# A change to a kernel

A Trainium2 kernel in Tile for eight cores. Each change is traced through the code before it is run; then its result is given, and at the end why.

## The inputs

From the reference program:

~~~python
D_MODEL = 1024
BATCH = 1
SEQ = 256
DEPTH = 2
HEAD_DIM = 64
HEADS_PER_GROUP = D_MODEL // (2 * HEAD_DIM)
ATTN_GROUPS = ((128, 1), (512, 4), (2048, 16))
N_GROUPS = len(ATTN_GROUPS)
N_ATTN_HEADS = N_GROUPS * HEADS_PER_GROUP
GROUP_WIDTH = HEADS_PER_GROUP * HEAD_DIM
ATTN_OUT = GROUP_WIDTH
BLOCK = 128
REL_BUCKETS = 32
REL_MAX_DIST = 2048
NEG = -1e30
SSM_WIDTH = D_MODEL // 2
SSM_GROUP = 16
SSM_GROUPS = SSM_WIDTH // SSM_GROUP
SSM_STATE = 64
DT_MIN = 1e-3
DT_MAX = 1e-1
D_FF = 2816
QKV_COLS = 3 * N_GROUPS * GROUP_WIDTH
IN_COLS = QKV_COLS + SSM_WIDTH + 2 * D_MODEL
N_MOD = 9
EPS = 1e-6
kernel_name = "hybrid_dilated_attn_s5_macaron_adaln"
~~~

The reference program's inputs, by name, type and shape, before any split over the cores:

~~~text
x: bfloat16 [1, 256, 1024]
c: bfloat16 [1, 1024]
w_ada: bfloat16 [2, 1024, 9216]
b_ada: bfloat16 [2, 9216]
norm_ffn1: bfloat16 [2, 1024]
w_ffn1_in: bfloat16 [2, 1024, 5632]
w_ffn1_out: bfloat16 [2, 2816, 1024]
norm_mix: bfloat16 [2, 1024]
w_in: bfloat16 [2, 1024, 7168]
rel_bias: bfloat16 [32, 24]
lam_re: bfloat16 [2, 32, 64]
lam_im: bfloat16 [2, 32, 64]
log_dt: bfloat16 [2, 32]
b_re: bfloat16 [2, 32, 64, 16]
b_im: bfloat16 [2, 32, 64, 16]
c_re: bfloat16 [2, 32, 16, 64]
c_im: bfloat16 [2, 32, 16, 64]
d_skip: bfloat16 [2, 32, 16]
w_glu: bfloat16 [2, 512, 2048]
w_attn_proj: bfloat16 [2, 512, 1024]
w_out: bfloat16 [2, 1024, 1024]
norm_ffn2: bfloat16 [2, 1024]
w_ffn2_in: bfloat16 [2, 1024, 5632]
w_ffn2_out: bfloat16 [2, 2816, 1024]
final_norm: bfloat16 [1024]
~~~

## The kernel

This version passes the check below. Parts that the changes do not touch are left out, as marked.

~~~python
import ml_dtypes
import numpy as np
import concourse.tile as tile
from concourse import bass, mybir
AF = mybir.ActivationFunctionType
ALU = mybir.AluOpType
AX = mybir.AxisListType
BF = mybir.dt.bfloat16
F16 = mybir.dt.float16
F32 = mybir.dt.float32
I32 = mybir.dt.int32
P = 128
HC = 130
D = 1024
DEPTH = 2
FF = 352
EPS = 1e-6
NEG = -1e30
GROUPS = ((128, 1), (512, 4), (2048, 16))
W8 = ("core_a", "core_b", "hbm")
TWO_PI = 6.283185
MAGIC = 12582912.0
# ... lines 23 to 43 left out
def _t5_bucket(dist):
    max_exact = 16
    d = np.maximum(dist, max_exact).astype(np.float32)
    large = max_exact + (np.log(d / max_exact) / np.log(2048 / max_exact) * (32 - max_exact)).astype(np.int32)
    large = np.minimum(large, 31)
    return np.where(dist < max_exact, dist, large).astype(np.int32)
def _bias_consts():
    onehot = np.zeros((32, 2, 7, 64), np.float32)
    mask = np.full((3, 2, 7, 64), NEG, np.float32)
    for off in range(2):
        for di in range(7):
            for n in range(63):
                d = 4 * (31 - n) - (di - 3) + 128 * off
                if d < 0:
                    continue
                onehot[_t5_bucket(np.array(d)), off, di, n] = 1.0
                for g, (window, dil) in enumerate(GROUPS):
                    if d % dil == 0 and d // dil <= window // dil:
                        mask[g, off, di, n] = 0.0
    full = np.concatenate([onehot, mask], 0).transpose(0, 2, 1, 3) if False else np.concatenate([onehot, mask], 0)
    return full.reshape(35, 896).astype(ml_dtypes.bfloat16)
class Recorder:
    LAT = {"PE": 0.2, "ACT": 0.16, "DVE": 0.13, "POOL": 0.1, "SP": 2.0}
    def __init__(self, nc):
        self.nc = nc
        self.ops, self.acc, self.tiles = [], {}, {}
        self.free, self.chan, self.slots = {}, 0.0, {}
        self.fill = None
        self.cut = True
        self.tail = 0.0
        self.glue = False
    class Op:
        pass
    def tile(self, t, key, bufs, warm=None):
        ap = t[:]
        self.tiles[ap.tensor.name] = dict(key=key, bufs=bufs, left=0, live=False, end=0.0, warm=warm)
        return t
    @staticmethod
    def region(ap):
        a = [list(x) for x in ap.ap]
        off = ap.offset
        row = a[0][0] or 1
        if not isinstance(off, int):
            return (0, 1 << 30, 0, 1 << 30)
        ext = sum(abs(s) * (n - 1) for s, n in a[1:]) + 1
        if ap.dtype == F32 or ap.dtype == I32:
            sz = 4
        else:
            sz = 2
        return (off // row, off // row + a[0][1], (off % row) * sz, (off % row + ext) * sz)
    def add(self, eng, fn, writes, reads, dur, lat=None, chan=0.0, fifo=False, merge=None):
        last = self.ops[-1] if self.ops else None
        if last is not None and not self.cut and last.eng == eng and ((merge is not None and last.merge == merge) or self.glue):
            op = last
            op.fns.append(fn)
            op.dur += dur
        else:
            op = Recorder.Op()
            op.idx, op.eng, op.fns, op.dur, op.chan, op.merge = len(self.ops), eng, [fn], dur, chan, merge
            op.lat = self.LAT[eng] if lat is None else lat
            op.deps, op.tiles, op.fifo, op.done, op.tail = set(), set(), fifo, None, self.tail
            self.ops.append(op)
        self.cut = False
        for aps, w in ((reads, False), (writes, True)):
            for ap in aps:
                nm = ap.tensor.name
                ti = self.tiles.get(nm)
                if ti is not None and nm not in op.tiles:
                    op.tiles.add(nm)
                    ti["left"] += 1
                psum = ti is not None and ti["key"] == "psum"
                reg = self.region(ap)
                lst = self.acc.setdefault(nm, [])
                for o, r, ow in lst:
                    if o is op:
                        continue
                    hit = r[0] < reg[1] and reg[0] < r[1] and r[2] < reg[3] and reg[2] < r[3]
                    if (psum and (w or ow or o.eng != op.eng)) or (hit and (w or ow)):
                        op.deps.add(o)
                lst.append((op, reg, w))
        return op
    def proxy(self, eng, real, queue=False):
        rec = self
        class E:
            def __getattr__(_, name):
                def call(*args, **kw):
                    rec.call(eng, real, name, args, kw)
                return call
        return E()
    @staticmethod
    def is_ap(v):
        return hasattr(v, "tensor") and hasattr(v, "ap") and hasattr(v, "dtype")
    def call(self, eng, real, name, args, kw):
        fn = lambda: getattr(real, name)(*args, **kw)
        if name == "dma_start":
            o, i = kw["out"], kw["in_"]
            nbytes = 2 * int(np.prod(o.shape))
            if eng == "SP":
                self.add("SP", fn, [o], [i], max(0.38, nbytes / 300e3), lat=2.0, fifo=True)
            else:
                self.add(eng, fn, [o], [i], 0.45, lat=2.0)
            return
        aps = [a for a in args if self.is_ap(a)]
        writes = [aps[0]]
        reads = aps[1:]
        for k, v in kw.items():
            if self.is_ap(v):
                (writes if k == "accum_out" else reads).append(v)
        n = max(int(np.prod(a.shape[1:])) for a in aps)
        small = all(a.dtype in (BF, F16) for a in aps)
        merge = None
        if eng == "PE":
            cols = int(np.prod(aps[0].shape[1:]))
            f32 = any(a.dtype == F32 for a in aps[1:])
            dur = max(cols, 64) * (4 if f32 else 1) * 0.00043 + 0.002
            merge = aps[0].tensor.name
        elif eng == "DVE":
            dur = (60 + (n / 2 if small else n)) * 0.00104
        elif eng == "ACT":
            dur = 0.1 + n * 0.00071
        else:
            dur = (0.3 if "scalar" in name else 0.2) + n * 0.0016
        self.add(eng, fn, writes, reads, dur, merge=merge)
    def flush(self, fixed=False, ahead=0.12, spare=3):
        ops = [o for o in self.ops if o.done is None]
        succ = {o: [] for o in ops}
        for o in ops:
            for d in o.deps:
                if d in succ:
                    succ[d].append(o)
        lastq = None
        for o in ops:
            o.prev = None
            if o.fifo:
                o.prev, lastq = lastq, o
        for o in reversed(ops):
            o.rank = o.tail + o.dur + max([s.rank + o.lat + o.chan for s in succ[o]], default=0.0)
        todo = {e: [] for e in ("PE", "ACT", "DVE", "POOL", "SP")}
        need = {o: sum(d in succ for d in o.deps) for o in ops}
        for o in ops:
            if need[o] == 0:
                todo[o.eng].append(o)
        order = {}
        for o in ops:
            for nm in sorted(o.tiles):
                ti = self.tiles[nm]
                if not ti["live"] and nm not in order.setdefault(ti["key"], []):
                    order[ti["key"]].append(nm)
        def earliest(o):
            t = self.free.get(o.eng, 0.0)
            if o.prev is not None:
                if o.prev.done is None:
                    return None
            for d in o.deps:
                lat = d.lat
                if d.eng == o.eng and d.chan == 0 and d.lat < 1:
                    lat = 0.0 if o.eng == "PE" else 0.12
                t = max(t, d.done + lat)
            wants = {}
            for nm in o.tiles:
                ti = self.tiles[nm]
                if ti["live"]:
                    continue
                wants.setdefault(ti["key"], []).append(nm)
            for key, nms in wants.items():
                bufs = self.tiles[nms[0]]["bufs"]
                sl = self.slots.setdefault(key, [0.0] * bufs)
                if len(sl) < len(nms):
                    return None
                inorder = order[key][0] in nms
                if not inorder and len(sl) - len(nms) < min(spare, bufs - 1 if bufs > 1 else 1):
                    return None
                t = max(t, sorted(sl)[len(nms) - 1])
            return t
        left = len(ops)
        fixed_iter = iter(ops)
        result = []
        while left:
            best = None
            if fixed:
                o = next(fixed_iter)
                best = (earliest(o), o)
                assert best[0] is not None
            else:
                cand = {}
                for e, lst in todo.items():
                    for o in lst:
                        t = earliest(o)
                        if t is not None:
                            cand.setdefault(e, []).append((t, o))
                if not cand:
                    raise RuntimeError("no schedulable instruction")
                e = min(cand, key=lambda e: min(t for t, _ in cand[e]))
                t0 = min(t for t, _ in cand[e])
                best = min(((t, o) for t, o in cand[e] if t <= t0 + ahead), key=lambda x: (-x[1].rank, x[1].idx))
            t, o = best
            if o in todo[o.eng]:
                todo[o.eng].remove(o)
            o.start = t
            o.gap = t - self.free.get(o.eng, 0.0)
            end = t + o.dur
            self.free[o.eng] = end
            if o.chan:
                self.chan = max(end, self.chan) + o.chan
                o.done = self.chan
            else:
                o.done = end
            for nm in o.tiles:
                ti = self.tiles[nm]
                if not ti["live"]:
                    ti["live"] = True
                    ti["first"] = o
                    sl = self.slots.setdefault(ti["key"], [0.0] * ti["bufs"])
                    sl.remove(min(sl))
                    if nm in order.get(ti["key"], []):
                        order[ti["key"]].remove(nm)
                ti["left"] -= 1
                ti["end"] = max(ti["end"], o.done + min(o.lat, 0.3))
                if ti["left"] == 0 and ti["key"] is not None:
                    self.slots[ti["key"]].append(ti["end"])
            for s in succ[o]:
                need[s] -= 1
                if need[s] == 0 and not fixed:
                    todo[s.eng].append(s)
            result.append(o)
            left -= 1
        result.sort(key=lambda o: (o.start, o.idx))
        if fixed:
            result = ops
        for o in result:
            if o.eng == "PE" and self.fill is not None and o.gap > 0.4:
                self.fill(o)
            for fn in o.fns:
                fn()
        self.cut = True
        return max(self.free.values())
def kernel(tc, ins, outs):
    nc = tc.nc
    out = outs[0]
    pid = nc.sync.partition_id()
    gpid = nc.gpsimd.partition_id()
    rec = Recorder(nc)
    V, S, G, T = rec.proxy("DVE", nc.vector), rec.proxy("ACT", nc.scalar), rec.proxy("POOL", nc.gpsimd), rec.proxy("PE", nc.tensor)
    Q = rec.proxy("SP", nc.sync)
# ... lines 288 to 296 left out
    with tc.sbuf_pool(name="wts", bufs=1) as wp, \
# ... lines 298 to 302 left out
         tc.tile_pool(name="dram", bufs=1, space=bass.MemoryType.DRAM) as dp:
        def mm(name, shape=(P, 512), dt=F32):
            t = pm.tile(list(shape), dt, name=name, tag="mm")
            n = int(np.prod(shape[1:]))
            warm = t if shape[0] == P and dt == F32 and n >= P else None
            return rec.tile(t, "psum", 8, warm)
        sm = mm
        def work(name, shape, dt=F32, bufs=None):
            nb = bufs or 2
            return rec.tile(kp.tile(list(shape), dt, name=name, tag=name, bufs=nb), "w_" + name, nb)
        def warm_fill(o):
            for nm in o.tiles:
                ti = rec.tiles[nm]
                if ti["warm"] is not None and ti["first"] is o:
                    t = ti["warm"]
                    ps = t[:]
                    if len(ps.shape) == 3:
                        ps = ps.rearrange("p a b -> p (a b)")
                    elif len(ps.shape) == 4:
                        ps = ps.rearrange("p a b c -> p (a b c)")
                    if o.merge != nm:
                        continue
                    for _ in range(int(min(o.gap, 4.0) * 0.4 / 0.054)):
                        nc.tensor.matmul(ps[:, 0:P], identb, pack[:, 0:P], start=True, stop=True)
        order_cm = tc.manual_schedule()
        order_cm.__enter__()
        prep_cm = tc.sbuf_pool(name="prep", bufs=1)
        tp = prep_cm.__enter__()
        warm = cp.tile([P, 1], F32, name="warm")
        V.memset(warm[:], 0.0)
        crow = cp.tile([P, 1], BF, name="crow")
        S.dma_start(out=crow[:], in_=ins["c"][:, :].rearrange("o p -> p o"))
        pack = cp.tile([P, 321], BF, name="pack")
        S.dma_start(out=pack[:], in_=c_pack[:, :])
        lamrows = tp.tile([8, P], BF, name="lamrows")
        S.dma_start(out=lamrows[0:4, :], in_=ins["lam_re"].rearrange("l (q g) p -> (l q) (g p)", g=2))
        S.dma_start(out=lamrows[4:8, :], in_=ins["lam_im"].rearrange("l (q g) p -> (l q) (g p)", g=2))
        ldt = tp.tile([4, 2, 1], BF, name="ldt")
        S.dma_start(out=ldt[:], in_=ins["log_dt"].rearrange("l (q g) -> (l q) g", g=2).unsqueeze(2))
        xin = cp.tile([P, 2, P], BF, name="xin")
        S.dma_start(out=xin[:], in_=ins["x"][0].rearrange("(h t) d -> t h d", h=2))
        S.activation(warm[:], warm[:], AF.Tanh)
        identb, flipb, iot = pack[:, 0:128], pack[:, 128:256], pack[:, 256:321]
        identf = cp.tile([P, P], F32, name="identf")
        identh = cp.tile([P, P], F16, name="identh")
        halfn = cp.tile([P, 1], F32, name="halfn")
        V.memset(halfn[:], -0.5 / D)
        nat = tp.tile([P, 4, 2, 4, 2, 16], BF, name="nat")
        V.memset(nat[:], 0.0)
        ca = cp.tile([P, 4, 2, 8, 32], BF, name="ca")
        V.memset(ca[:], 0.0)
        V.tensor_copy(identf[:], identb)
        V.tensor_copy(identh[:], identb)
        badarows = cp.tile([18, P], BF, name="badarows")
        normrows = cp.tile([6, P], BF, name="normrows")
        for i, nm in enumerate(("norm_ffn1", "norm_mix", "norm_ffn2")):
            G.dma_start(out=normrows[2 * i:2 * i + 2, :], in_=ins[nm][:, :])
        rbsel = cp.tile([35, 3], BF, name="rbsel")
        V.tensor_copy(rbsel[32:35, :], identb[32:35, 32:35])
# ... lines 362 to 365 left out
        oh = tp.tile([35, 896], BF, name="oh")
        G.dma_start(out=oh[:], in_=c_onehot[:, :])
        dsk = tp.tile([4, 1, 32], BF, name="dsk")
        G.dma_start(out=dsk[:], in_=ins["d_skip"].rearrange("l (q g) c -> (l q) (g c)", g=2).unsqueeze(1))
        bin_ = tp.tile([P, 2, 4, 16], BF, name="bin")
        for ri, nm in enumerate(("b_re", "b_im")):
            G.dma_start(out=bin_[:, ri], in_=ins[nm].rearrange("l (q g) p c -> (g p) (l q) c", g=2))
        craw = tp.tile([P, 2, 64], BF, name="craw")
        for ri, nm in enumerate(("c_re", "c_im")):
            G.dma_start(out=craw[:, ri], in_=ins[nm].rearrange("l g c p -> (l g c) p"))
        sgn = cp.tile([P, 1], F32, name="sgn")
        cactf = cp.tile([P, 1], F32, name="cactf")
        cact = cp.tile([P, 2], BF, name="cact")
        S.activation(sgn[:], crow[:], AF.Tanh, scale=0.5)
        V.tensor_scalar(sgn[:], sgn[:], 0.5, 0.5, op0=ALU.mult, op1=ALU.add)
        V.tensor_tensor(cactf[:], sgn[:], crow[:], op=ALU.mult)
        V.tensor_copy(cact[:, 0:1], cactf[:])
        V.tensor_tensor(cact[:, 1:2], cactf[:], cact[:, 0:1], op=ALU.subtract)
        modown = [cp.tile([P, 9], F32, name=f"modown{l}") for l in range(2)]
        bada = cp.tile([P, 18], F32, name="bada")
        normv = cp.tile([P, 6], F32, name="normv")
        def tr_rows(dst, src, n, name):
            pt = sm(name, (P, n), BF)
            T.transpose(pt[:, :n], src, identb[0:n, 0:n])
            V.tensor_copy(dst, pt[:, :n])
        def ada_load(l, m):
            wt = ap_.tile([P, D], BF, name="adaw", tag="adaw")
            rec.tile(wt, "adaw", 5)
            for q in range(2):
                Q.dma_start(out=wt[:, q * 512:(q + 1) * 512], in_=ins["w_ada"][l, :, m * D + q * 512:m * D + (q + 1) * 512])
            return wt
        class Ada:
            def __init__(self, l, m0, m1):
                self.l, self.m0, self.m1 = l, m0, m1
                n = m1 - m0
                self.send = ep.tile([P, n, 8], F32, name=f"adas{l}_{m0}")
                self.recv = ep.tile([P, 8, n], F32, name=f"adar{l}_{m0}")
                self.w = {}
            def load(self, ms):
                for m in ms:
                    self.w[m] = ada_load(self.l, m)
            def mul(self, ms):
                for m in ms:
                    ps = sm("adap", (P, 8, 2))
                    for e in range(8):
                        T.matmul(ps[:, e, :], self.w[m][:, e * P:(e + 1) * P], cact[:], start=True, stop=True)
                    V.reduce_sum(self.send[:, m - self.m0, :], ps[:], axis=AX.X)
            def trigger(self, cc):
                exchange(cc, self.recv[:], self.send[:], rearrange="R p m S -> S p R m")
            def finish(self):
                l, m0, m1 = self.l, self.m0, self.m1
                V.reduce_sum(modown[l][:, m0:m1], self.recv[:].rearrange("p r m -> p m r"), axis=AX.X)
                V.tensor_tensor(modown[l][:, m0:m1], modown[l][:, m0:m1], bada[:, l * 9 + m0:l * 9 + m1], op=ALU.add)
                for i in range(m0 // 3, m1 // 3):
                    make_mod(l, i)
        def load_ffn_in(l, i):
            t = wp.tile([P, 8, 2, FF], BF, name=f"w1_{l}_{i}", tag="w1", bufs=3)
            rec.tile(t, "w1", 3)
            w = ins["w_ffn1_in" if i == 0 else "w_ffn2_in"]
            for k in range(8):
                Q.dma_start(
                    out=t[:, k, :, :],
                    in_=w[l, k * P:(k + 1) * P, :].rearrange("p (t c) -> p t c", t=2)[:, :, bass.ds(pid * FF, FF)],
                )
            return t
        def load_ffn_out(l, i):
            t = wp.tile([P, 3, D], BF, name=f"w2_{l}_{i}", tag="w2", bufs=3)
            rec.tile(t, "w2", 3)
            w = ins["w_ffn1_out" if i == 0 else "w_ffn2_out"]
            for k in range(3):
                n = min(P, FF - k * P)
                for q in range(2):
                    Q.dma_start(out=t[0:n, k, q * 512:(q + 1) * 512], in_=w[l, k * P:k * P + n, q * 512:(q + 1) * 512])
            return t
        def load_mix(l):
            w = ins["w_in"]
            wqkv = wp.tile([P, 8, 3, 3, 64], BF, name=f"wqkv{l}")
# ... lines 443 to 449 left out
            wu = wp.tile([P, 8, 64], BF, name=f"wu{l}")
            srcu = w[l, :, 4608:5120].rearrange("(k p) c -> p k c", p=P)
            Q.dma_start(out=wu[:], in_=srcu[:, :, bass.ds(pid * 64, 64)])
            wg = wp.tile([P, 8, 2, P], BF, name=f"wg{l}")
# ... lines 454 to 457 left out
            woy = wp.tile([P, 8, 2, P], BF, name=f"woy{l}")
# ... lines 459 to 462 left out
            wo = wp.tile([P, 8, P], BF, name=f"wo{l}")
# ... lines 464 to 467 left out
        def ebuf(name, shape, dt=BF):
            return ep.tile(list(shape), dt, name=name)
        bufs = {}
        for l in range(DEPTH):
            for hf in range(2):
                for i in range(3):
                    bufs["st", l, i, hf] = ebuf(f"st{l}{i}{hf}", (P, 8), F32)
                    if l == 0:
                        bufs["h", l, i, hf] = ebuf(f"h{l}{i}{hf}", (P, 8, HC), F16)
                    elif i < 2:
                        bufs["h", l, i, hf] = bufs["h", 0, i, hf]
                for key, nm in ((("pr", l, 0, hf), "pr0"), (("pr", l, 1, hf), "pr1"), (("oy", l, hf), "oy"), (("mg", l, hf), "mg")):
                    if l == 1 and nm != "pr1":
                        bufs[key] = bufs[(key[0], 0) + key[2:]]
                    elif l == 0:
                        bufs[key] = ebuf(f"{nm}{l}{hf}", (P, 8, P), F16 if nm[:2] == "pr" else BF)
        for hf in range(2):
            bufs["fin", hf] = bufs["pr", 1, 0, hf]
        modc = [[None] * 3 for _ in range(2)]
        ssm = {}
        bias = {}
        def make_mod(l, i):
            t = cp.tile([P, 2], F32, name=f"modc{l}{i}")
            V.scalar_tensor_tensor(t[:, 0:1], modown[l][:, 3 * i + 1:3 * i + 2], 1.0, normv[:, 2 * i + l:2 * i + l + 1], op0=ALU.add, op1=ALU.mult)
            V.tensor_scalar(t[:, 1:2], modown[l][:, 3 * i + 2:3 * i + 3], 0.5 if i == 1 else 0.25, None, op0=ALU.mult)
            modc[l][i] = t
        def rsqrt(ssum, n, name, E=None):
            E = E or V
            w = work("rs_" + name, (P, 6))
            E.tensor_scalar(w[:, 0:1], ssum, 1.0 / n, EPS, op0=ALU.mult, op1=ALU.add)
            E.tensor_scalar(w[:, 1:2], ssum, -0.5 / n, -0.5 * EPS, op0=ALU.mult, op1=ALU.add)
            E.tensor_scalar(w[:, 2:3].bitcast(I32), w[:, 0:1].bitcast(I32), -0.5, 1597463007.0, op0=ALU.mult, op1=ALU.add)
            y = w[:, 2:3]
            for it in range(2):
                E.tensor_scalar(w[:, 3:4], y, y, w[:, 1:2], op0=ALU.mult, op1=ALU.mult)
                E.tensor_scalar(w[:, 4 + it:5 + it], w[:, 3:4], 1.5, y, op0=ALU.add, op1=ALU.mult)
                y = w[:, 4 + it:5 + it]
            return y
        def ssm_prep():
            ldtb = tp.tile([4, 2, 64], BF, name="ldtb")
            V.tensor_copy(ldtb[:], ldt[:].to_broadcast([4, 2, 64]))
            dskb = tp.tile([4, 4, 32], BF, name="dskb")
            V.tensor_copy(dskb[:], dsk[:].to_broadcast([4, 4, 32]))
            lam = tp.tile([P, 8], F32, name="lam")
            ldtc = tp.tile([P, 4], F32, name="ldtc")
            dcol = tp.tile([P, 4], F32, name="dcol")
            tr_rows(lam[:], lamrows[:], 8, "tr_lam")
            tr_rows(ldtc[:], ldtb[:].rearrange("a g p -> a (g p)"), 4, "tr_ldt")
            tr_rows(dcol[:], dskb[:].rearrange("a j c -> a (j c)"), 4, "tr_d")
            lre, lim = lam[:, 0:4], lam[:, 4:8]
            dt = tp.tile([P, 4], F32, name="dt")
            S.activation(dt[:], ldtc[:], AF.Exp)
            lr = tp.tile([P, 4], F32, name="lr")
            V.tensor_tensor(lr[:], lre, dt[:], op=ALU.mult)
            f1 = tp.tile([P, 4], F32, name="f1")
            V.tensor_tensor(f1[:], lim, dt[:], op=ALU.mult)
            V.tensor_scalar(f1[:], f1[:], 1.0 / (2 * np.pi), None, op0=ALU.mult)
            yield
            def frac(dst, src, tmp):
                V.tensor_scalar(tmp, src, MAGIC, -MAGIC, op0=ALU.add, op1=ALU.add)
                V.tensor_tensor(dst, src, tmp, op=ALU.subtract)
            tmp4 = tp.tile([P, 4], F32, name="tmp4")
            frac(f1[:], f1[:], tmp4[:])
            ph = tp.tile([P, 4, 4, 2], F32, name="ph")
            pht = tp.tile([P, 4, 4, 2], F32, name="pht")
            mag = tp.tile([P, 4, 4], F32, name="mag")
            for m in range(4):
                V.tensor_scalar(ph[:, m, :, 0], f1[:], float(m + 1), 0.25, op0=ALU.mult, op1=ALU.add)
                V.tensor_scalar(ph[:, m, :, 1], f1[:], float(m + 1), None, op0=ALU.mult)
                S.activation(mag[:, m, :], lr[:], AF.Exp, scale=float(m + 1))
            frac(ph[:], ph[:], pht[:])
            yield
            tph = tp.tile([P, 2, 4, 65], F32, name="tph")
            tpt = tp.tile([P, 2, 4, 65], F32, name="tpt")
            f4 = tp.tile([P, 4], F32, name="f4")
# ... lines 543 to 550 left out
            tcs = cp.tile([P, 2, 4, 65], F32, name="tcs")
            rec.cut = True
            rec.glue = True
            S.activation(tcs[:], tph[:], AF.Sin, scale=TWO_PI)
            S.activation(ph[:], ph[:], AF.Sin, scale=TWO_PI)
            S.activation(tmp4[:], tmp4[:], AF.Exp)
            rec.glue = False
            rec.cut = True
            yield
            tsg = cp.tile([P, 3, 4, 65], F32, name="tsg")
            V.tensor_scalar(tsg[:, 0], tcs[:, 1], -1.0, None, op0=ALU.mult)
            S.activation(tsg[:, 1], tcs[:, 1], AF.Copy)
            S.activation(tsg[:, 2], tcs[:, 1], AF.Copy, scale=-1.0)
            apw = tp.tile([P, 4, 2, 4], F32, name="apw")
            for ri in range(2):
                V.tensor_tensor(apw[:, :, ri, :], mag[:], ph[:, :, :, ri], op=ALU.mult)
            yield
            den = tp.tile([P, 4], F32, name="den")
            am1 = tp.tile([P, 4], F32, name="am1")
            fre = tp.tile([P, 2, 4], F32, name="fre")
# ... lines 571 to 584 left out
            bb = tp.tile([P, 2, 4, 16], F32, name="bb")
            t1 = tp.tile([P, 4, 16], F32, name="bt1")
            t2 = tp.tile([P, 4, 16], F32, name="bt2")
            def bc16(ap):
                return ap.unsqueeze(2).to_broadcast([P, 4, 16])
# ... lines 590 to 596 left out
            apr = tp.tile([P, 3, 2, 4], F32, name="apr")
            for j in range(3):
                V.tensor_copy(apr[:, j], apw[:, 2 - j])
            crows = tp.tile([P, 2, P], BF, name="crows")
            gsel = tp.tile([P, 2], F32, name="gsel")
# ... lines 602 to 604 left out
            ct = tp.tile([P, 3, 4, 32], F32, name="ct")
            for ri in range(2):
                pt = sm("ctr", (P, P), BF)
                T.transpose(pt[:], crows[:, ri], identb)
                S.activation(ct[:, ri].rearrange("p a c -> p (a c)"), pt[:], AF.Copy)
            S.activation(ct[:, 2], ct[:, 0], AF.Copy, scale=-1.0)
            S.activation(ca[:, :, 0, 3, :], ct[:, 0], AF.Copy)
            S.activation(ca[:, :, 1, 3, :], ct[:, 1], AF.Copy, scale=-1.0)
            yield
            ssm["prep"] = (apw, apr, bb, ct, dcol)
            mg = cp.tile([P, 2, 2, 2, 33], F32, name="mg")
# ... lines 616 to 621 left out
        wz = cp.tile([P, 4, 2, P], BF, name="wz")
        tin = cp.tile([P, 4, P], BF, name="tin")
        def ssm_out_matrices(l, E):
            apw, apr, bb, ct, dcol = ssm["prep"]
            u1 = tp.tile([P, 2, 2, 32], F32, name=f"cu1{l}")
            u2 = tp.tile([P, 2, 2, 32], F32, name=f"cu2{l}")
            for m in (0, 2):
                for ri in range(2):
                    def cw(k):
                        return ct[:, k, 2 * l:2 * l + 2].unsqueeze(1).to_broadcast([P, 2, 2, 32])
                    def aw(k):
                        return apw[:, m:m + 2, k, 2 * l:2 * l + 2].unsqueeze(3).to_broadcast([P, 2, 2, 32])
# ... lines 634 to 638 left out
        def ssm_in_matrices(l):
            apw, apr, bb, ct, dcol = ssm["prep"]
            ls = slice(2 * l, 2 * l + 2)
            ta = tp.tile([P, 3, 2, 16], F32, name=f"bta{l}")
            tb = tp.tile([P, 3, 2, 16], F32, name=f"btb{l}")
            def wide(src, ri):
                return src[:, ls].unsqueeze(1).to_broadcast([P, 3, 2, 16]), apr[:, :, ri, ls].unsqueeze(3).to_broadcast([P, 3, 2, 16])
            for ri, op in ((0, ALU.subtract), (1, ALU.add)):
                a0_, a1_ = wide(bb[:, ri], 0)
# ... lines 648 to 675 left out
        def bias_prep():
            vals = tp.tile([3, 14, 64], BF, name="bvals")
            for i in range(2):
                pb = mm("pbias", (3, 7, 64))
                T.matmul(pb[:], rbsel[:], oh[:, i * 448:(i + 1) * 448], start=True, stop=True)
                V.tensor_copy(vals[:, 7 * i:7 * i + 7, :], pb[:])
            yield
            vd = dp.tile([14, 3, 64], BF, name="vd")
            Q.dma_start(out=vd[:].rearrange("m g n -> g m n"), in_=vals[:])
            yield
            for bt in range(2):
                b = cp.tile([P, 4, 3, 64], BF, name=f"brev{bt}")
                bf = b[:].rearrange("p a g n -> p (a g n)")
                for j in range(4):
                    a = vd[:]
                    src = bass.AP(a.tensor, a.offset + (bt * 7 + 3 - j) * 192, [[1, 32], [1, 736]])
                    Q.dma_start(out=bf[j * 32:(j + 1) * 32, 0:736], in_=src)
                bias[bt] = b
        ctx = {}
        def sem_of(cc):
            return cc.sems[ctx["n"]]
        def next_sem(cc):
            s = cc.sems[ctx["n"]]
            ctx["n"] += 1
            return s
        def exchange(cc, dst, src, **pattern):
            def go():
                s = next_sem(cc)
                inc = cc.remote_dma_broadcast_einops(dst, src, remote_sem=s, **pattern)
                cc.wait_inc(s, inc, acquire=[dst])
            big = int(np.prod(dst.shape[1:])) > 256
            rec.add("POOL", go, [dst], [src], 0.12, lat=1.3, chan=0.74 if big else 0.03)
        def gather(cc, dst, src):
            pat = "R p f -> S p R f" if len(dst.shape) == 3 else "R p f -> S p (R f)"
            exchange(cc, dst, src, repeat=pat)
        Rb, Rc = {}, {}
        def stat(cc, l, i, hf):
            sq = work("sq", (P, P), bufs=1)
            S.activation(sq[:], xT[:, hf, :], AF.Square)
            ps = sm("pstat", (P, 1))
            T.matmul(ps[:], sq[:], halfn[:], start=True, stop=True)
            st = work("st", (P, 1))
            V.tensor_scalar(st[:], ps[:], -0.5 * EPS / 8, None, op0=ALU.add)
            sta = bufs["st", l, i, hf]
            gather(cc, sta[:], st[:])
        def rms_col(l, i, hf):
            sta = bufs["st", l, i, hf]
            w = work("rs", (P, 6), bufs=3)
            V.reduce_sum(w[:, 0:1], sta[:], axis=AX.X)
            V.tensor_scalar(w[:, 1:2].bitcast(I32), w[:, 0:1].bitcast(I32), -0.5, 519526879.0, op0=ALU.mult, op1=ALU.add)
            y = w[:, 1:2]
            for it in range(2):
                V.tensor_scalar(w[:, 2:3], y, y, w[:, 0:1], op0=ALU.mult, op1=ALU.mult)
                V.tensor_scalar(w[:, 3 + it:4 + it], w[:, 2:3], 1.5, y, op0=ALU.add, op1=ALU.mult)
                y = w[:, 3 + it:4 + it]
            Rc[hf] = y
        def norm(cc, l, i, hf):
            hb = work("hb", (P, HC), F16)
            V.tensor_scalar(hb[:, 0:P], xT[:, hf, :], modc[l][i][:, 0:1], None, op0=ALU.mult)
            V.tensor_copy(hb[:, P:HC], modown[l][:, 3 * i:3 * i + 1].to_broadcast([P, 2]))
            gather(cc, bufs["h", l, i, hf][:], hb[:])
        def rms(l, i, hf):
            r = Rc[hf]
            pr = sm("prb", (P, P))
            T.matmul(pr[:], r.to_broadcast([P, P]), identf[:], start=True, stop=True)
            rb = work(f"rb{hf}", (P, P))
            S.activation(rb[:], pr[:], AF.Copy)
            Rb[hf] = rb
        def times_r(dst, src, hf, n, k):
            b = work(f"bcol{k}", (P, k), bufs=4)
            V.tensor_copy(b[0:n], src[0:n, :, P])
            V.tensor_tensor(dst, src[0:n, :, 0:P], Rb[hf][0:n, :].unsqueeze(1).to_broadcast([n, k, P]), op=ALU.mult)
            return b
        acts = {}
        def ffn_in(cc, l, i, hf):
# ... lines 751 to 753 left out
            acts[hf] = act
            tiles = [(ti, min(P, FF - ti * P)) for ti in range(3)]
            abs_, t1s, ths, bs = {}, {}, {}, {}
            def mul(ti, n):
                ab = mm("ab", (P, 2, HC))
                abs_[ti] = ab
                for s in range(2):
                    for r in range(8):
                        T.matmul(ab[0:n, s, 0:P + 1], wa[:, r, s, ti * P:ti * P + n], h[:, r, 0:P + 1], start=(r == 0), stop=(r == 7))
            def half1(ti, n):
                t1s[ti] = t1 = work("t1", (P, 2, P))
                bs[ti] = b = times_r(t1[0:n], abs_[ti], hf, n, 2)
                S.activation(t1[0:n, 0, :], t1[0:n, 0, :], AF.Identity, bias=b[0:n, 0:1])
                ths[ti] = th = work("th", (P, P))
                S.activation(th[0:n], t1[0:n, 0, :], AF.Tanh, scale=0.5)
            def half2(ti, n):
                t1, th, b = t1s[ti], ths[ti], bs[ti]
                m = work("fm", (P, P))
                V.scalar_tensor_tensor(m[0:n], th[0:n], 1.0, t1[0:n, 0, :], op0=ALU.add, op1=ALU.mult)
                V.scalar_tensor_tensor(act[0:n, ti, :], t1[0:n, 1, :], b[0:n, 1:2], m[0:n], op0=ALU.add, op1=ALU.mult)
            rms(l, 2 * i, hf)
            for t in tiles:
                mul(*t)
                half1(*t)
                half2(*t)
        def ffn_out(cc, l, i, hf):
# ... lines 780 to 782 left out
            for half in range(2):
# ... lines 784 to 789 left out
                if half == 0:
                    S.activation(send[:, 0:4, :], pp[:], AF.Copy)
                else:
                    V.tensor_copy(send[:, 4:6, :], pp[:, 0:2, :])
                    S.activation(send[:, 6:8, :], pp[:, 2:4, :], AF.Copy)
            recv = bufs["pr", l, i, hf]
            exchange(cc, recv[:], send[:], rearrange="R p S f -> S p R f")
        def ffn_red(cc, l, i, hf):
            recv = bufs["pr", l, i, hf]
            pr = sm("pred", (P, P))
            for r in range(8):
                T.matmul(pr[:], identh[:], recv[:, r, :], start=(r == 0), stop=(r == 7))
            if l == DEPTH - 1 and i == 1:
                V.scalar_tensor_tensor(
                    xn[:, hf, :].rearrange("p (k j) -> p j k", j=4), pr[:].rearrange("p (j k) -> p j k", j=4), modc[l][2 * i][:, 1:2],
                    xT[:, hf, :].rearrange("p (j k) -> p j k", j=4), op0=ALU.mult, op1=ALU.add)
            else:
                V.scalar_tensor_tensor(xT[:, hf, :], pr[:], modc[l][2 * i][:, 1:2], xT[:, hf, :], op0=ALU.mult, op1=ALU.add)
        kTs, Vs, carry = {}, {}, {}
        mst = {}
        def mix_in(cc, l, hf):
            h = bufs["h", l, 1, hf]
            W = wm[l]
# ... lines 813 to 840 left out
        def mix_ew(cc, l, hf):
            pv, pu = mst[hf]["pv"], mst[hf]["pu"]
            v = work("v", (P, 3, 64), F16, bufs=4)
            V.scalar_tensor_tensor(v[:], pv[:, 0, :].rearrange("p (g e) -> p g e", g=3), Rc[hf], vbs[l][:], op0=ALU.mult, op1=ALU.add)
            Vs[l, hf] = v
            un = work("un", (64, 1, P), bufs=1)
# ... lines 847 to 856 left out
        def mix_logits(cc, l, hf):
            qT = mst[hf]["qT"]
            lgs = []
            for n_, (kb, bt) in enumerate([(0, 1), (1, 0)] if hf else [(0, 0)]):
                lg = mm("lg", (P, 3, P))
                T.matmul(lg[:], flipb, bias[bt][:, :, :, 0:32].rearrange("p a g n -> p g a n"), start=True, stop=False)
                rec.cut = True
                for g in range(3):
                    T.matmul(lg[:, g, :], qT[:, g, :], kTs[l, kb][:, g, :], start=False, stop=(g == 2))
                lgs.append((lg, kb))
            mst[hf]["lgs"] = lgs
# ... lines 868 to 908 left out
        def mix_z(cc, l, hf):
            u2 = mst[hf]["u2"]
            pz = sm("pz", (P, 3, 2, 32))
            for k, ri in enumerate((0, 1, 0)):
                for q in range(2):
                    T.matmul(pz[:, k, q, :], ssm["wz"][:, 2 * l + q, ri, :], u2[:, q, :], start=True, stop=True)
            mst[hf]["pz"] = pz
        def mix_scan(cc, l, hf):
# ... lines 917 to 919 left out
            def cosb(lo):
                return tcs[:, 0:1, 2 * l:2 * l + 2, lo:lo + 32].to_broadcast([P, 2, 2, 32])
            def sinb(k, lo):
                return tsg[:, k:k + 2, 2 * l:2 * l + 2, lo:lo + 32]
# ... lines 924 to 929 left out
            if hf:
                V.tensor_copy(zb[:, :, :, 0:1], carry[l][:, :, :, 32:33])
            else:
                V.memset(zb[:, :, :, 0:1], 0.0)
            V.tensor_tensor(zb[:, :, :, 1:33], z1[:], z2[:], op=ALU.add)
# ... lines 935 to 944 left out
        def mix_ssm_out(cc, l, hf):
            u2, xb, pay = mst[hf]["u2"], mst[hf]["xb"], mst[hf]["pay"]
            py = sm("py", (P, P))
            for q in range(2):
                for j in range(4):
                    o = py[64 + q * 32:64 + (q + 1) * 32, j * 32:(j + 1) * 32]
                    T.matmul(o, ssm["tin"][:, 2 * l + q, j * 32:(j + 1) * 32], u2[:, q, :], start=True, stop=False)
                    for ri in range(2):
                        T.matmul(o, ssm["ca"][:, 2 * l + q, ri, 4 + j, :], xb[:, ri, q, :], start=False, stop=(ri == 1))
            y = py[64:128, :]
            y2 = work("y2", (P, P), bufs=1)[64:128]
            y3 = work("y3", (P, P), bufs=1)[64:128]
            S.activation(y2, y, AF.Square, scale=0.044715 ** 0.5)
            V.scalar_tensor_tensor(y3, y2, 1.0, y, op0=ALU.add, op1=ALU.mult)
            S.activation(y2, y3, AF.Tanh, scale=0.7978845608028654)
            V.scalar_tensor_tensor(pay[64:128, :], y2, 1.0, y, op0=ALU.add, op1=ALU.mult)
            gather(cc, bufs["oy", l, hf][:], pay[:])
        def mix_gates(cc, l, hf):
            h = bufs["h", l, 1, hf]
            W = wm[l]
            pg = mm("pg", (P, 2, HC))
            for t in range(2):
                for r in range(8):
                    T.matmul(pg[:, t, 0:P + 1], W["g"][:, r, t, :], h[:, r, 0:P + 1], start=(r == 0), stop=(r == 7))
            mst[hf]["pg"] = pg
        def mix_gates_ew(cc, l, hf):
            pg = mst[hf]["pg"]
            gt = work("gt", (P, 2, P))
            b = times_r(gt[:], pg, hf, P, 2)
            b5 = work("b5", (P, 2))
            V.tensor_scalar(b5[:], b[:], 0.5, None, op0=ALU.mult)
            for t in range(2):
                S.activation(gt[:, t, :], gt[:, t, :], AF.Tanh, scale=0.5, bias=b5[:, t:t + 1])
            gs4 = work("gs4", (P, P))
            V.tensor_scalar(gs4[:], gt[:, 1, :], 0.25, 0.25, op0=ALU.mult, op1=ALU.add)
            gates[hf] = (gt, gs4)
        gates = {}
        def mix_proj(cc, l, hf):
            W = wm[l]
# ... lines 984 to 994 left out
            t3 = work("t3", (P, P), bufs=1)
            S.activation(t3[:], pgl[:, 1, :], AF.Tanh, scale=0.25)
            m2 = work("m2", (P, P), bufs=1)
            V.scalar_tensor_tensor(m2[:], t3[:], 1.0, pgl[:, 0, :], op0=ALU.add, op1=ALU.mult)
# ... lines 999 to 1002 left out
        def mix_out(cc, l, hf):
            W = wm[l]
            mall = bufs["mg", l, hf]
            pw = sm("pw", (P, P))
            for r in range(8):
                T.matmul(pw[:], W["o"][:, r, :], mall[:, r, :], start=(r == 0), stop=(r == 7))
            V.scalar_tensor_tensor(xT[:, hf, :], pw[:], modc[l][1][:, 1:2], xT[:, hf, :], op0=ALU.mult, op1=ALU.add)
        def final(cc, hf):
            pt = sm("pfin", (P, P))
            T.transpose(pt[:], xn[:, hf, :], identf[:])
            fp = work("fpay", (P, P), F16)
            V.tensor_copy(fp[:], pt[:])
            fin = bufs["fin", hf]
            gather(cc, fin[:], fp[:])
            fl = fin[:].rearrange("p r d -> p (r d)")
            sqs = rec.tile(lp.tile([P, D], BF, name="fsq", tag="fsq", bufs=1), "fsq", 1)
            ss = work("fss", (P, 1))
            S.activation(sqs[:], fl, AF.Square, accum_out=ss[:])
            r = rsqrt(ss[:], D, "f")
            res = rec.tile(lp.tile([P, D], BF, name="fres", tag="fres", bufs=2), "fres", 2)
            V.scalar_tensor_tensor(res[:], fl, r, fnorm[:], op0=ALU.mult, op1=ALU.mult)
            Q.dma_start(out=out[0, hf * P:(hf + 1) * P, :], in_=res[:])
        A, B = 0, 1
        def mixing(cc, l):
            for hf in (A, B):
                rms_col(l, 1, hf)
                mix_in(cc, l, hf)
                mix_logits(cc, l, hf)
                mix_ew(cc, l, hf)
                mix_soft(cc, l, hf)
                mix_z(cc, l, hf)
# ... lines 1034 to 1043 left out
        def ffns(cc, l, i, nxt):
# ... lines 1045 to 1048 left out
            for hf in (A, B):
                rec.tail = 12.0 if nxt == "last" and hf == A else 0.0
                ffn_red(cc, l, i, hf)
                rec.tail = 0.0
                if nxt is None:
                    final(cc, hf)
                elif nxt != "last":
# ... lines 1056 to 1058 left out
        a1 = Ada(1, 0, 9)
        shared = [b[:] for key, b in bufs.items() if key[0] != "fin" and key[1] == 0] + [a.recv[:] for a in (a0, a0b, a0c, a1)]
        w1, w2, wm = {}, {}, {}
        prep, biasp = ssm_prep(), bias_prep()
        rec.flush(fixed=True)
        rec.fill = warm_fill
        a0.load(range(0, 3))
        Q.dma_start(
# ... lines 1067 to 1072 left out
        with tc.collective(replica_groups=groups8, shared_outs=shared, sems=24) as cc:
# ... lines 1074 to 1076 left out
            xT = cp.tile([P, 2, P], F32, name="xT")
# ... lines 1078 to 1110 left out
            for l in range(2):
                for g in (ssm_out_matrices(l, G if l == 0 else V), ssm_in_matrices(l), ssm_chunk_matrices(l)):
                    for _ in g:
                        pass
# ... lines 1115 to 1117 left out
            a1.trigger(cc)
            rec.tail = 25.0
            a1.finish()
            rec.tail = 0.0
            w1[1, 1] = load_ffn_in(1, 1)
            w2[1, 1] = load_ffn_out(1, 1)
            ffns(cc, 0, 1, "last")
            rec.flush()
        prep_cm.__exit__(None, None, None)
        late_cm = tc.sbuf_pool(name="late", bufs=1, reuse_waits="tile")
        lp = late_cm.__enter__()
        for hf in range(2):
            bufs["h", 1, 2, hf] = lp.tile([P, 8, HC], F16, name=f"h12{hf}")
            bufs["pr", 1, 1, hf] = lp.tile([P, 8, P], F16, name=f"pr1{hf}")
        xn = lp.tile([P, 2, P], F32, name="xn")
        fnorm = lp.tile([P, D], BF, name="fnorm")
# ... lines 1134 to 1147 left out
~~~

## The check

Each version is built for the chip and then run in the instruction-level simulator with its race detector on. The run must end, and the outputs must be finite and agree with the reference within bounds. A version can fail by a data race, a semaphore race, a deadlock, NaN or inf, wrong values, a read of memory that it has not written, or a refusal by the build. The simulator fills memory that was never written with NaN and refuses most reads of bytes that still belong to an earlier tile. Tile gives a tile its slot at its first write; tiles of one tag take their slots in the order in which the code first writes them, while other ready work may be reordered; a deadlock over slots is found when the kernel is built. The race detector takes semaphore waits and drains, with what follows from them, as order. Queue order serves between TensorE's matmuls and transposes, except in the row-tile case below; on another engine it does not order a compute instruction's write after an earlier compute instruction's read, whatever the distance. It also counts as data races, when nothing orders them, two engines on one PSUM bank and 32-partition quadrant, reads included; two matmuls from different row tiles of one tiling mode into one bank and quadrant; and two Pool instructions in which different Q7 cores both read or both write the same 16 partitions, the cores being counted from each operand's start partition. A wait on an engine's compute instruction covers its earlier compute instructions. Most reads of SBUF or PSUM bytes last written under another tensor's name are refused, padding included.

## Change 1, to the kernel above

~~~diff
--- before.py
+++ after.py
@@ -67,7 +67,7 @@
     def __init__(self, nc):
         self.nc = nc
         self.ops, self.acc, self.tiles = [], {}, {}
-        self.free, self.chan, self.slots = {}, 0.0, {}
+        self.free, self.chan, self.slots, self.hw = {}, 0.0, {}, 0.0
         self.fill = None
         self.cut = True
         self.tail = 0.0
@@ -101,7 +101,7 @@
             op = Recorder.Op()
             op.idx, op.eng, op.fns, op.dur, op.chan, op.merge = len(self.ops), eng, [fn], dur, chan, merge
             op.lat = self.LAT[eng] if lat is None else lat
-            op.deps, op.tiles, op.fifo, op.done, op.tail = set(), set(), fifo, None, self.tail
+            op.deps, op.tiles, op.fifo, op.done, op.tail, op.hw = set(), set(), fifo, None, self.tail, None
             self.ops.append(op)
         self.cut = False
         for aps, w in ((reads, False), (writes, True)):
@@ -139,9 +139,10 @@
             o, i = kw["out"], kw["in_"]
             nbytes = 2 * int(np.prod(o.shape))
             if eng == "SP":
-                self.add("SP", fn, [o], [i], max(0.38, nbytes / 300e3), lat=2.0, fifo=True)
+                op = self.add("SP", fn, [o], [i], max(0.38, nbytes / 290e3), lat=0.5, chan=nbytes / 350e3, fifo=True)
             else:
-                self.add(eng, fn, [o], [i], 0.45, lat=2.0)
+                op = self.add(eng, fn, [o], [i], 0.36 if eng == "ACT" else 1.0, lat=0.5, chan=nbytes / 350e3)
+            op.hw = eng != "POOL"
             return
         aps = [a for a in args if self.is_ap(a)]
         writes = [aps[0]]
@@ -191,6 +192,8 @@
                     order[ti["key"]].append(nm)
         def earliest(o):
             t = self.free.get(o.eng, 0.0)
+            if o.hw:
+                t = max(t, self.hw)
             if o.prev is not None:
                 if o.prev.done is None:
                     return None
@@ -243,8 +246,10 @@
             o.gap = t - self.free.get(o.eng, 0.0)
             end = t + o.dur
             self.free[o.eng] = end
+            if o.hw:
+                self.hw = end
             if o.chan:
-                self.chan = max(end, self.chan) + o.chan
+                self.chan = max(end + (0.25 if o.hw is None else 0.65), self.chan) + o.chan
                 o.done = self.chan
             else:
                 o.done = end
@@ -491,18 +496,6 @@
             V.scalar_tensor_tensor(t[:, 0:1], modown[l][:, 3 * i + 1:3 * i + 2], 1.0, normv[:, 2 * i + l:2 * i + l + 1], op0=ALU.add, op1=ALU.mult)
             V.tensor_scalar(t[:, 1:2], modown[l][:, 3 * i + 2:3 * i + 3], 0.5 if i == 1 else 0.25, None, op0=ALU.mult)
             modc[l][i] = t
-        def rsqrt(ssum, n, name, E=None):
-            E = E or V
-            w = work("rs_" + name, (P, 6))
-            E.tensor_scalar(w[:, 0:1], ssum, 1.0 / n, EPS, op0=ALU.mult, op1=ALU.add)
-            E.tensor_scalar(w[:, 1:2], ssum, -0.5 / n, -0.5 * EPS, op0=ALU.mult, op1=ALU.add)
-            E.tensor_scalar(w[:, 2:3].bitcast(I32), w[:, 0:1].bitcast(I32), -0.5, 1597463007.0, op0=ALU.mult, op1=ALU.add)
-            y = w[:, 2:3]
-            for it in range(2):
-                E.tensor_scalar(w[:, 3:4], y, y, w[:, 1:2], op0=ALU.mult, op1=ALU.mult)
-                E.tensor_scalar(w[:, 4 + it:5 + it], w[:, 3:4], 1.5, y, op0=ALU.add, op1=ALU.mult)
-                y = w[:, 4 + it:5 + it]
-            return y
         def ssm_prep():
             ldtb = tp.tile([4, 2, 64], BF, name="ldtb")
             V.tensor_copy(ldtb[:], ldt[:].to_broadcast([4, 2, 64]))
@@ -704,7 +697,7 @@
                 inc = cc.remote_dma_broadcast_einops(dst, src, remote_sem=s, **pattern)
                 cc.wait_inc(s, inc, acquire=[dst])
             big = int(np.prod(dst.shape[1:])) > 256
-            rec.add("POOL", go, [dst], [src], 0.12, lat=1.3, chan=0.74 if big else 0.03)
+            rec.add("POOL", go, [dst], [src], 0.12, lat=0.45, chan=0.74 if big else 0.03)
         def gather(cc, dst, src):
             pat = "R p f -> S p R f" if len(dst.shape) == 3 else "R p f -> S p (R f)"
             exchange(cc, dst, src, repeat=pat)
@@ -722,13 +715,15 @@
             sta = bufs["st", l, i, hf]
             w = work("rs", (P, 6), bufs=3)
             V.reduce_sum(w[:, 0:1], sta[:], axis=AX.X)
+            Rc[hf] = newton(w)
+        def newton(w):
             V.tensor_scalar(w[:, 1:2].bitcast(I32), w[:, 0:1].bitcast(I32), -0.5, 519526879.0, op0=ALU.mult, op1=ALU.add)
             y = w[:, 1:2]
             for it in range(2):
                 V.tensor_scalar(w[:, 2:3], y, y, w[:, 0:1], op0=ALU.mult, op1=ALU.mult)
                 V.tensor_scalar(w[:, 3 + it:4 + it], w[:, 2:3], 1.5, y, op0=ALU.add, op1=ALU.mult)
                 y = w[:, 3 + it:4 + it]
-            Rc[hf] = y
+            return y
         def norm(cc, l, i, hf):
             hb = work("hb", (P, HC), F16)
             V.tensor_scalar(hb[:, 0:P], xT[:, hf, :], modc[l][i][:, 0:1], None, op0=ALU.mult)
@@ -1017,8 +1012,10 @@
             fl = fin[:].rearrange("p r d -> p (r d)")
             sqs = rec.tile(lp.tile([P, D], BF, name="fsq", tag="fsq", bufs=1), "fsq", 1)
             ss = work("fss", (P, 1))
-            S.activation(sqs[:], fl, AF.Square, accum_out=ss[:])
-            r = rsqrt(ss[:], D, "f")
+            S.activation(sqs[:], fl, AF.Square, scale=D ** -0.5, accum_out=ss[:])
+            w = work("rs", (P, 6), bufs=3)
+            V.tensor_scalar(w[:, 0:1], ss[:], -0.5, -0.5 * EPS, op0=ALU.mult, op1=ALU.add)
+            r = newton(w)
             res = rec.tile(lp.tile([P, D], BF, name="fres", tag="fres", bufs=2), "fres", 2)
             V.scalar_tensor_tensor(res[:], fl, r, fnorm[:], op0=ALU.mult, op1=ALU.mult)
             Q.dma_start(out=out[0, hf * P:(hf + 1) * P, :], in_=res[:])
~~~

### Trace

**1. The hunks, in the diff's order.**
- `__init__`: adds a Python float `self.hw = 0.0`. No memory is touched.
- `add`: each new `Op` gets `op.hw = None`.
- `call`, DMA branch: new `dur`, `lat=0.5`, `chan=nbytes / 350e3`; the returned op gets `op.hw = eng != "POOL"`.
- `earliest`: for `o.hw` true, `t = max(t, self.hw)`.
- Commit in `flush`: `self.hw = end`; the `chan` advance gains 0.25 or 0.65.
- `rsqrt` is removed, and with it the tag `rs_f` ([128, 6] F32, two slots).
- `exchange`: `lat` goes from 1.3 to 0.45.
- `rms_col`: its tail becomes `newton(w)`.
- `final`: `Square` gets `scale=D ** -0.5`, and a tile of tag `rs` (three slots) replaces `rs_f`.

**2. Python state of the recorder.** Does every op carry `hw` before it is read? The constructor line sets `op.hw` on every new `Op`. `add` ends with `return op`, so `op.hw = eng != "POOL"` has an object to write to. Could a DMA be merged into an activation, making a mixed op `hw`? Merging needs `merge is not None and last.merge == merge` or `self.glue`. A DMA has `merge=None`, and the printed `glue` span holds only three `S.activation` calls, with `rec.cut = True` on both sides. No mixed op arises.

**3. Can the new times emit an op before its dependency?** Emission follows `result.sort(key=lambda o: (o.start, o.idx))`. An op enters `todo` only when `need` is zero, and `t = max(t, d.done + lat)`.

For a DMA, `done` is now `self.chan = max(end + 0.65, self.chan) + o.chan`, which is above its start. For example, one `w_ada` half of 128×512 bf16 has 131072 bytes: `dur` 0.452, `chan` 0.374. Started at t=0 on an idle channel it ends at 0.452 and is done at 1.476; its reader starts no earlier than 1.976.

An exchange has `hw` None, so it gets 0.25 and then 0.74 or 0.03. A lower `lat` of 0.45 still leaves the reader after `done`. The shortcut for a same-engine dependency needs `d.chan == 0`, and every DMA now has positive `chan`. The sort therefore remains a topological order of the recorded dependencies. An optimistic estimate only lengthens a real wait, since semaphores come from the tracked accesses and from `cc.wait_inc(s, inc, acquire=[dst])`.

**4. Accesses the recorder does not see as overlapping.** The write of `vd` has region rows 0 to 3 (row step 64). The reads use `[[1, 32], [1, 736]]`, hence row 1; with offset 192 their rows are 192 to 224. The recorder finds no overlap there. Can the read now be issued first? Both are `Q.dma_start`, so both have `fifo=True`, and `if o.prev.done is None: return None` keeps code order on SP. Start times on SP rise because `self.free["SP"] = end`. The write is still traced first, and a tracked wait orders completion; queue order alone would not, as the Trainium skill's DMA page warns. `fifo` survives the diff, so the question closes.

**5. Slots under a different order.** An op takes a slot at `t >= sorted(sl)[len(nms) - 1]`. A freed slot is stamped `ti["end"] = max(ti["end"], o.done + min(o.lat, 0.3))`, later than the start of every reader of the old tile recorded for that flush. All users of the old tile recorded for that flush are thus emitted before the new tile's first write.

Can the greedy choice run out? For `psum`, eight slots with `spare=3`: a tile that is not next in order needs `len(sl) - 1 >= 3`, so the last three slots go to tiles in code order. The rule is untouched, but which tiles run ahead can change with times. The interior of `mix_soft` and `mixing` is left out, so the peak of live tiles cannot be counted. Nothing printed shows a shortage.

In the fixed first flush, `assert best[0] is not None` could fail only through slots or `prev`; the `hw` line returns no None.

**6. Cross-core reuse of shared buffers.** `h[1,0,hf]` aliases `h[0,0,hf]`, `pr[1,0]` aliases `pr[0,0]`, and likewise `oy`, `mg` and `fin`. Could a cheaper exchange let one core overwrite a peer's unread data?
- A peer reads `h[0,0,A]` in `ffn_in`, and its later `pr` payload depends on that. The overwriting core needs `pr` from all eight before `ffn_red`, and the next `h` of A derives from that `xT`.
- `pr[0,0]` is read by `ffn_red`; the peer's later statistics, `h` and `oy` payloads follow from it before layer 1 sends `pr` again.
- `oy` is read before `mg` is sent; `mg` is read before the next payload from `xT`.
- `fin` follows the last `ffn_red`, which rests on all cores having passed layer 1's first one.

These are data chains, independent of modelled times.

**7. Semaphores.** `next_sem` runs inside `go`, at emission. Eight cores build the same order from the same model, with no pid-dependent cost: `nbytes` comes from `o.shape`. The number of exchanges is unchanged, so `sems=24` serves the same count. Pool's waits follow a topological order, so no core waits on a send queued behind that wait.

**8. Extra warm matmuls.** `o.gap > 0.4` depends on the new times, so `warm_fill` may fire for other tiles. It writes `ps[:, 0:P]` only if the op is the tile's first and `o.merge == nm`, with `start=True, stop=True`. The printed real groups open with `start=True`. The Trainium skill's PSUM page says that flag clears the bits in the bank and overwrites, so warm values do not add in. Its quadrant limit matters for `py`: it covers rows 64 to 127, each group starts there, and only `py[64:128, :]` is read. These are PE-to-PE in one tile, the warm ones 128 rows each, before any reader.

**9. `newton` in numbers.** For `rms_col`, `w[:, 0:1]` is −0.5(mean+EPS), as before. For `final`, scale 1/32 makes the accumulator Σ(x/32)² = Σx²/1024 = mean; then `ss*-0.5 - 0.5*EPS` gives −0.5(mean+EPS).

Seed: the int32 bits of −0.5m are −2³¹ + bits(m) − 2²³. Times −0.5 this is 2³⁰ + 2²² − bits(m)/2. Adding 519526879 gives 1073741824 + 4194304 + 519526879 = 1597463007 minus bits(m)/2, the removed constant exactly. The loop forms `y*y*w0`, then `(… + 1.5)*y`: columns 3 and 4, two steps, as before.

Is any column read unwritten? Columns 0, 1, 2, 3 are each written first, 4 is returned, 5 is never read. The two pointer scalars are both F32, so they have the same dtype, as the Trainium skill's VectorE page requires.

**10. Tag `rs`, names and space.** `work("rs", (P, 6), bufs=3)` has the same shape and count in both places. At the end, final A and final B take one slot each; the earlier `Rc` tiles were last read in `rms` of `ffn_in` or, those of `mixing`, in `mix_ew`, before the last `ffn_red`. Three slots suffice. `newton` is a closure defined before any call runs. The only printed call of `rsqrt` was in `final`. SBUF shrinks by one tag.

**11. Weighing.** No fault follows from the printed lines. The riskiest new access is the first write of the shared `rs` tile in `final`; it closes on `bufs=3` with earlier readers done, and its value on the constant sum in step 9. What remains is the altered schedule meeting slots in left-out code. The forecast is a pass.

Verdict before the run: it passes the check (chance of passing: 88 in 100).

### Result

The version passed the check.

## Why change 1 passed

A near version was refused by the build:

~~~text
AssertionError: tensor_scalar on nc.gpsimd: op0=add and op1=pow must each be one of bypass, add, subtract, mult, max, min, is_equal, is_gt, is_ge, is_le, is_lt, the Pool engine's TENSOR_SCALAR op set (neuron-cc: NCC_IXCG966 "Instruction engine check failed (Pool)"; a bit-vector op pair is a Vector-engine-only form there, NCC_IBIR766). not_equal and the bit-vector ops run on nc.vector.tensor_scalar; divide, pow, mod and abs_max on neither engine's tensor_scalar
~~~

From that version to this one (the hunks that bear on the fault; 2 others are left out):

~~~diff
--- before.py
+++ after.py
@@ -498,8 +497,4 @@
             V.tensor_scalar(t[:, 1:2], modown[l][:, 3 * i + 2:3 * i + 3], 0.5 if i == 1 else 0.25, None, op0=ALU.mult)
             modc[l][i] = t
-        def rsqrt(ssum, name):
-            w = work("rs_" + name, (P, 1))
-            G.tensor_scalar(w[:], ssum, EPS, -0.5, op0=ALU.add, op1=ALU.pow)
-            return w[:]
         def ssm_prep():
             ldtb = tp.tile([4, 2, 64], BF, name="ldtb")
@@ -714,13 +709,20 @@
             T.matmul(ps[:], sq[:], halfn[:], start=True, stop=True)
             st = work("st", (P, 1))
-            V.tensor_copy(st[:], ps[:])
+            V.tensor_scalar(st[:], ps[:], -0.5 * EPS / 8, None, op0=ALU.add)
             sta = bufs["st", l, i, hf]
             gather(cc, sta[:], st[:])
         def rms_col(l, i, hf):
             sta = bufs["st", l, i, hf]
-            w = work("rs", (P, 2), bufs=3)
+            w = work("rs", (P, 6), bufs=3)
             V.reduce_sum(w[:, 0:1], sta[:], axis=AX.X)
-            G.tensor_scalar(w[:, 1:2], w[:, 0:1], EPS, -0.5, op0=ALU.add, op1=ALU.pow)
-            Rc[hf] = w[:, 1:2]
+            Rc[hf] = newton(w)
+        def newton(w):
+            V.tensor_scalar(w[:, 1:2].bitcast(I32), w[:, 0:1].bitcast(I32), -0.5, 519526879.0, op0=ALU.mult, op1=ALU.add)
+            y = w[:, 1:2]
+            for it in range(2):
+                V.tensor_scalar(w[:, 2:3], y, y, w[:, 0:1], op0=ALU.mult, op1=ALU.mult)
+                V.tensor_scalar(w[:, 3 + it:4 + it], w[:, 2:3], 1.5, y, op0=ALU.add, op1=ALU.mult)
+                y = w[:, 3 + it:4 + it]
+            return y
         def norm(cc, l, i, hf):
             hb = work("hb", (P, HC), F16)
@@ -1012,5 +1014,7 @@
             ss = work("fss", (P, 1))
             S.activation(sqs[:], fl, AF.Square, scale=D ** -0.5, accum_out=ss[:])
-            r = rsqrt(ss[:], "f")
+            w = work("rs", (P, 6), bufs=3)
+            V.tensor_scalar(w[:, 0:1], ss[:], -0.5, -0.5 * EPS, op0=ALU.mult, op1=ALU.add)
+            r = newton(w)
             res = rec.tile(lp.tile([P, D], BF, name="fres", tag="fres", bufs=2), "fres", 2)
             V.scalar_tensor_tensor(res[:], fl, r, fnorm[:], op0=ALU.mult, op1=ALU.mult)
~~~

The easiest place to break is the inverse square root in `final`, now the same `newton(w)` that `rms_col` uses. It expects `w[:, 0:1]` to hold -0.5(mean+EPS). `scale=D ** -0.5` makes the accumulator the mean, and `V.tensor_scalar(w[:, 0:1], ss[:], -0.5, -0.5 * EPS, ...)` supplies the rest. The seed agrees: 1073741824 + 4194304 + 519526879 = 1597463007, the constant of the removed `rsqrt`. Every operation in `newton` is `mult` or `add` on `V`.

The near version is the same idea with `G.tensor_scalar(..., op0=ALU.add, op1=ALU.pow)`, in both `rsqrt` and `rms_col`. The build refused it: `pow` is outside Pool's `tensor_scalar` op set, and the message says neither engine's `tensor_scalar` has it. The message names the op pair, not the call; the one in `rms_col` is likely reached first. The deciding rule comes from the message.

The altered timing model is safe for order: an op enters `todo` only when `need` is zero, and `t = max(t, d.done + lat)` with `done` past the start keeps dependencies ahead after the sort. Readers of the received data are ordered by `cc.wait_inc(s, inc, acquire=[dst])`, which holds this core's later accesses of `dst` until the count.

On a chip. No chip run of this version is shown, and a pass in the simulator leaves that open.

The trace in hindsight. The forecast was right. Step 9 decided the arithmetic and step 3 the order; both recount.

Step 4 is false for one read: "The recorder finds no overlap there". At `bt` 0, `j` 3 the offset is (0 + 3 - 3) × 192 = 0, so the region has rows 0 to 32 and meets the write's rows 0 to 3. Only the other seven of eight reads miss, and the `fifo` argument still covers those.

Step 7 is loose in "Pool's waits follow a topological order": by default `wait_inc` executes no Pool wait and holds no engine; it makes later accesses of `dst` wait.

Step 5 left slot pressure open because the body of `mix_soft` and part of `mixing` are left out. The pass settles it for this schedule.

To carry over. When a kernel's inverse square root is rewritten, check each ALU op against the engine's permitted set and recompute the seed and scale the shared routine expects. When a scheduler's time model changes, check that a dependent's start still lies after its producer's.
